# A change to a kernel

A Trainium2 kernel in raw Bass. Each change is traced through the code before it is run; then its result is given, and at the end why.

## The inputs

From the reference program:

~~~python
D_MODEL = 2048
BATCH = 1
SEQ = 256
DEPTH = 1
ML_HEADS = 8
ML_QK_DIM = D_MODEL // 2 // ML_HEADS
ML_V_DIM = D_MODEL // ML_HEADS
ML_QK_WIDTH = ML_HEADS * ML_QK_DIM
ML_WIDTH = ML_HEADS * ML_V_DIM
GATE_SOFTCAP = 15.0
DN_HEADS = 16
DN_HEAD_DIM = D_MODEL // DN_HEADS
DN_WIDTH = DN_HEADS * DN_HEAD_DIM
CONV_WIDTH = 4
CHUNK = 64
NORM_EPS = 1e-6
IN_SIZES = (ML_QK_WIDTH, ML_QK_WIDTH, ML_WIDTH, ML_WIDTH, ML_WIDTH, ML_HEADS, ML_HEADS,
            3 * DN_WIDTH, DN_WIDTH, DN_HEADS, DN_HEADS,
            D_MODEL, D_MODEL)
IN_DIM = sum(IN_SIZES)
OUT_DIM = ML_WIDTH + DN_WIDTH
GRID_W = 64
CTX_LEN = 256
MIX_WIDTH = D_MODEL
DA_HEADS = 8
DA_QK_DIM = 64
DA_V_DIM = 2 * DA_QK_DIM
DA_WIDTH = DA_HEADS * DA_V_DIM
NA_HEADS = 8
NA_HEAD_DIM = 128
NA_WIDTH = NA_HEADS * NA_HEAD_DIM
NA_WIN_ROWS = 8
NA_WIN_COLS = 16
Q_BLOCK = 128
ROPE_BASE = 10000.0
SUBLN_EPS = 1e-5
IN_COLS = 4 * DA_WIDTH + 4 * NA_WIDTH
NA_OFF = 4 * DA_WIDTH
_drawn_inputs = setup_inputs
def setup_inputs(seed=0):
    out = dict(first_inputs(seed))
    for name, value in second_inputs(seed + 1).items():
        if name != "x":
            out[name + "_2"] = value
    return out
def setup_inputs(seed=0):
    import zlib
    import numpy as np
    out = dict(_drawn_inputs(seed))
    spreads = {}
    factors = {'ml_i_bias': 8.0,
     'ml_norm_w': 8.0,
     'dn_norm_w': 4.661,
     'norm_g_2': 8.0,
     'b_mod_2': 4.325,
     'lam_q1_2': 64.0,
     'lam_k1_2': 64.0,
     'lam_q2_2': 6.157,
     'lam_k2_2': 5.509,
     'subln_g_2': 36.472,
     'rpb_2': 8.0,
     'final_g_2': 8.449}
    for name, (base, spread) in spreads.items():
        noise = np.random.default_rng([zlib.crc32(name.encode()), seed]).standard_normal(out[name].shape)
        drawn = base * np.exp(spread * noise) if base else spread * noise
        out[name] = __import__('jax').numpy.asarray(drawn.astype(out[name].dtype))
    for name, factor in factors.items():
        out[name] = (out[name] * factor).astype(out[name].dtype)
    return out
~~~

## The kernel

This version passes the check below. Parts that the changes do not touch are left out, as marked.

~~~python
from collections import namedtuple
from contextlib import ExitStack
import concourse.bass as bass
from concourse import mybir
F32 = mybir.dt.float32
F32R = mybir.dt.float32r
ALU = mybir.AluOpType
ACT = mybir.ActivationFunctionType
AX = mybir.AxisListType.X
T = 256
D = 2048
KT = D // 128
NEG = -1.0e30
KB = 1024
NW, MLW, NG, CV, CC, BM, DNW, SUB, CONV, VCOLS = 0, 16, 32, 48, 64, 80, 128, 129, 130, 322
NR, NH, AHEAD = 5, 5, 3
Unit = namedtuple("Unit", "kind n w row col mode src")
def unit_table():
# ... lines 19 to 25 stand in the diff
        t.append(Unit("gb", n, "w_in", 0, 18480 + 512 * n, "tok", "u"))
        t.append(Unit("yb", n, "w_out", KT, 512 * n, "tok", "h"))
    for half in range(2):
        t.append(Unit("mlq", half, "w_in", 0, 512 * half, "ch", "u"))
        t.append(Unit("mlk", half, "w_in", 0, 1024 + 512 * half, "ch", "u"))
        for m in (2 * half, 2 * half + 1):
            t.append(Unit("mlv", m, "w_in", 0, 2048 + 512 * m, "tok", "u"))
    for half in range(2):
        for n in (2 * half, 2 * half + 1):
            t.append(Unit("mlo", n, "w_in", 0, 4096 + 512 * n, "tok", "u"))
        for n in (2 * half, 2 * half + 1):
            t.append(Unit("mlz", n, "w_in", 0, 6144 + 512 * n, "tok", "u"))
    for n in range(4):
        t.append(Unit("ga", n, "w_in", 0, 16432 + 512 * n, "tok", "u"))
    for n in range(4):
        t.append(Unit("ya", n, "w_out", 0, 512 * n, "tok", "h"))
    for kind, col, mode in (("kaC", 1024, "two"), ("vaC", 2048, "tok"), ("vbC", 6144, "tok"), ("kbC", 5120, "two")):
        for m in range(2):
            t.append(Unit(kind, m, "w_in2", 0, col + 512 * m, mode, "u"))
    for kind, col, mode in (("kaX", 1024, "two"), ("vaX", 2048, "tok"), ("qa", 0, "two"), ("kbX", 5120, "two"),
                            ("vbX", 6144, "tok"), ("qb", 4096, "two"), ("sa", 3072, "tok"), ("sb", 7168, "tok")):
        for m in range(2):
            t.append(Unit(kind, m, "w_in2", 0, col + 512 * m, mode, "h"))
    for n in range(4):
        t.append(Unit("out", n, "w_out2", 0, 512 * n, "tok", "o"))
    return t
UNITS = unit_table()
NUMBER = {(u.kind, u.n): k for k, u in enumerate(UNITS)}
SLOTS = [(k, i) for k in range(len(UNITS)) for i in range(8)]
_a, _b = NUMBER["out", 0], NUMBER["out", 1]
# ... lines 56 to 58 left out
USES = [(k, h) for k, u in enumerate(UNITS) for h in range(2 if u.mode == "two" else 1)]
USE = {use: q for q, use in enumerate(USES)}
LAST = {k: s for s, (k, i) in enumerate(SLOTS) if i == 7}
def end(kind, n):
    return LAST[NUMBER[kind, n]]
class Steps:
    def __init__(self, sem, steps):
        self.sem, self.place, self.count = sem, {s: i for i, s in enumerate(steps)}, 0
        assert len(self.place) == len(steps)
    def at(self, step, k=0):
        return self.sem, k * len(self.place) + self.place[step] + 1
    def inc(self, step, k=0):
        self.count += 1
        assert self.at(step, k)[1] == self.count, (step, k, self.count)
        return self.sem, 1
# ... lines 74 to 99 left out
def timetable():
    plan = {s / 2: [] for s in range(-2, 2 * NS)}
    def steps(stage, first, count, rate=1.0):
        for k in range(count):
            plan[first + int(k / rate)].append(stage)
    def at(stage, first, slots):
        for k in slots:
            plan[first + k].append(stage)
# ... lines 108 to 111 left out
    for n in range(4):
        at(("mask", n), end("qkv", 3 * n + 2), MASK if n else FIRST_MASK)
        at(("exp", n), end("qkv", 3 * n + 2), EXP if n else FIRST_EXP)
        for stage, slots in (("scores", SCORES), ("decayed", DECAYED), ("diagonal", DIAGONAL), ("blocks", BLOCKS),
# ... lines 116 to 118 left out
            at((stage, n), end("qkv", 3 * n + 2), slots)
    for k in range(12):
        at(("cv", k), end("qkv", k), CONVS if k % 3 < 2 else CONVS[:6] if k > 2 else (1, 2, 3, 4, 5, 6.5, 7))
    at("hb", end("dnz", 3), HB)
# ... lines 123 to 125 left out
    steps("mlrow", end("mlk", 0), 1)
    for half in range(2):
        at(("ml", half), end("mlv", 2 * half + 1), ML)
        at(("mln", half), end("mlv", 2 * half + 1), (20,))
    at("ha", end("mlz", 3), HA)
    at("lam", end("mlz", 3), LAM)
    steps("ctx", end("ga", 3), 1)
    steps("ctx", end("ga", 3) + 6, 3)
    steps("ctx", end("ga", 3) + 9, 9)
    for n in range(4):
        at(("yae", n), end("ya", n), (0, 1, 2, 3, 4) if n < 3 else (0, 1, 1, 2, 3))
    at("h1", end("ya", 3), H1)
    at("hx", end("ya", 3), HX)
    for k, (kind, m) in enumerate((("kaX", 0), ("kaX", 1), ("qa", 0), ("qa", 1))):
        at(("rope", k), end(kind, m), ROPE if k < 3 else ROPE3)
    at("atta", end("qa", 1), ATTA)
    at("attan", end("qa", 1), (38,))
    at("attb", end("qb", 1), ATTB)
    at("oa", end("sa", 1), OA_)
    at("ob", end("sb", 1), OB_)
    at("row", 0, (end("ga", 3) + 2, end("qb", 1) + 30))
    return plan
PLAN = timetable()
def take_turns(stages, s):
    for name in PLAN[s]:
        if name in stages:
            next(stages[name], None)
def hybrid_program(nc, A, out):
    with ExitStack() as ctx:
        def sb(name, shape, dt=F32):
            return ctx.enter_context(nc.sbuf_tensor(name, shape, dt))
        def overlay(nbytes, *alts):
# ... lines 158 to 168 left out
            ctx.enter_context(nc.sbuf_tensor("region_" + alts[0][0][0], [128, nbytes // 4], F32))
# ... lines 170 to 216 left out
        U = overlay(32 * KB,
                    [("uHL", [128, 2, KT, T], F32R)],
                    [("kTaX", [128, 8, T], F32), ("vaX", [128, 2, 1024], F32),
                     ("kTbX", [128, 8, T], F32), ("vbX", [128, 2, 1024], F32)],
                    [("oaH", [128, 8, T], F32R), ("oaL", [128, 8, T], F32R),
                     ("obH", [128, 8, T], F32R), ("obL", [128, 8, T], F32R)])
        R = overlay(80 * KB + 64,
                    [("qk", [128, 8, T], F32), ("vv", [128, 4, T], F32),
                     ("yth", [128, 2, 4, T], F32),
# ... lines 226 to 229 left out
                     ("sq0", [128, 4, T], F32), ("OB", [128, 2, D], F32)],
# ... lines 231 to 234 left out
                    [("hHL", [128, 2, KT, T], F32R), pad("p2", 16),
                     ("thb", [128, 2, 512], F32), ("tmp", [128, 2, 512], F32), pad("p3", 8), ("p3b", [128, 16], F32),
                     ("yacc", [128, 2, D], F32)],
                    [("qT", [128, 8, T], F32), ("kT", [128, 8, T], F32), ("vml", [128, 2, 8, 257], F32),
                     ("hA", [128, 2, D], F32),
                     ("mth", [128, 2, 512], F32), ("mtmp", [128, 2, 512], F32),
                     ("Em", [128, 2, 384], F32), ("PTm", [128, 2, 384], F32)],
                    [pad("p4", 32), ("hres", [128, 2, D], F32), ("p4b", [128, 16], F32),
                     ("tha", [128, 2, D], F32)],
                    [pad("p5", 32), ("OA", [128, 2, 1024], F32), ("qT2", [128, 8, T], F32),
                     ("kTaC", [128, 8, T], F32), ("vaC", [128, 2, 1024], F32),
                     ("kTbC", [128, 8, T], F32), ("vbC", [128, 2, 1024], F32)],
                    [pad("p6", 48), ("OB2", [128, 2, 1024], F32), ("SGb", [128, 2, 1024], F32),
                     ("xhat", [128, 2, D], F32)],
                    [("hfin", [128, 2, D], F32), ("res", [128, 2, D], F32), ("WX0", [128, 2, 2, 512], F32R),
                     ("WX1", [128, 2, 2, 512], F32R), pad("p7", 16), ("growb", [128, D], F32),
# ... lines 251 to 257 stand in the diff
                    [("fw", [128, D], F32)],
                    [("E1", [128, 512], F32), ("E2", [128, 512], F32), ("att", [128, 2, 512], F32),
                     ("aT", [128, 2, 512], F32), ("bias", [128, 4, 256], F32)],
                    [("fg", [128, D], F32)])
        uHL, hHL = U["uHL"], R["hHL"]
        uH, uL, hH, hL = uHL[:, 0], uHL[:, 1], hHL[:, 0], hHL[:, 1]
        oaH, oaL, obH, obL = (U[n] for n in ("oaH", "oaL", "obH", "obL"))
        kTaX, vaX, kTbX, vbX = (U[n] for n in ("kTaX", "vaX", "kTbX", "vbX"))
# ... lines 266 to 271 stand in the diff
        qT, kT, vml, hA, mth, mtmp, Em, PTm = (R[n] for n in ("qT", "kT", "vml", "hA", "mth", "mtmp", "Em", "PTm"))
        hres, tha = R["hres"], R["tha"]
        OA, qT2, kTaC, vaC, kTbC, vbC = (R[n] for n in ("OA", "qT2", "kTaC", "vaC", "kTbC", "vbC"))
        OB2, SGb, xhat = R["OB2"], R["SGb"], R["xhat"]
        hfin, res, growb = R["hfin"], R["res"], R["growb"]
        WX = [R[f"WX{k}"] for k in range(3)]
        macc, macT, cin, fw = Z["macc"], Z["macT"], Z["cin"], Z["fw"]
        wmr = tuple(tuple(w[:, k, :] for k in range(2)) for w in (Z["wm0"], Z["wm1"])) + ((wm2[:, :], C["wm3"][:, :]),)
        E1, E2, att, aT, bias = (Z[n] for n in ("E1", "E2", "att", "aT", "bias"))
        fg = Z["fg"]
        zth = yth[:, 0, :, :].rearrange("p (a b) t -> p a (b t)", a=2)
        ztmp = yth[:, 1, :, :].rearrange("p (a b) t -> p a (b t)", a=2)
        GB = [ctx.enter_context(nc.psum_tensor(f"GB{i}", [128, 512], F32)) for i in range(4)]
# ... lines 285 to 289 left out
        weights = {n: A[k].rearrange("a (kt p) c -> p (a kt) c", p=128) for n, k in (
            ("w_in", "w_in"), ("w_out", "w_out"), ("w_in2", "w_in_2"), ("w_out2", "w_out_2"), ("w_mod", "w_mod_2"))}
# ... lines 292 to 294 left out
        mul, add, sub, mx, mn = ALU.mult, ALU.add, ALU.subtract, ALU.max, ALU.min
# ... lines 296 to 301 left out
        def half(bank, j):
            return bank[:, 256 * j:256 * j + 256]
        def sem(name):
            return ctx.enter_context(nc.semaphore(name))
        def steps(name, *names):
            return Steps(sem(name), names)
# ... lines 308 to 310 left out
        mask_in, unit_in, cos_in, sin_in, nmask_in, lam_in = (
            sem(n + "_in") for n in ("mask", "unit", "cos", "sin", "nmask", "lam"))
# ... lines 313 to 315 left out
        cin_in, x2_in, fw_in, fg_in, h1_in = (sem(n + "_in") for n in ("cin", "x2", "fw", "fg", "h1"))
# ... lines 317 to 323 left out
        slot = steps("slot", "mm")
        last_pe = steps("last_pe", "mm")
# ... lines 326 to 343 left out
        def turn_act(e, base, H, pairs, scale, shift, *free):
            for k in range(pairs):
# ... lines 346 to 349 left out
                for j in range(2):
                    c = 2 * k + j
                    a = e.activation(H[:, c, :], half(SB[k % 4], j), ACT.Identity, scale=scale(c),
# ... lines 353 to 355 left out
        def turn_dve(e, base, H, L, pairs, scale, shift):
            for k in range(pairs):
                e.wait_ge(*tr_act.at("h", base + k))
                if shift:
                    if k:
                        e.wait_ge(*tr_dve.at("l", base + k - 1))
                    for j in range(2):
                        c = 2 * k + j
                        v = e.tensor_scalar(half(tsc, j), half(SB[k % 4], j), scale(c), shift(c), mul, add)
                    v.then_inc(*tr_dve.inc("k", base + k))
                    e.wait_ge(*tr_dve.at("k", base + k))
                    for j in range(2):
                        c = 2 * k + j
                        v = e.tensor_tensor(L[:, c, :], half(tsc, j), f32(H[:, c, :]), sub)
                    v.then_inc(*tr_dve.inc("l", base + k))
                else:
                    for j, name in enumerate(("k", "l")):
                        c = 2 * k + j
                        e.scalar_tensor_tensor(out=L[:, c, :], in0=half(SB[k % 4], j), scalar=scale(c),
# ... lines 375 to 389 left out
        def gates_pe(e, bank):
# ... lines 391 to 394 left out
            for k in range(KT):
                for n, a in enumerate((uH, uL)):
# ... lines 397 to 417 left out
        def gates_act(e):
            e.wait_ge(wsm_in, 16)
            e.wait_ge(*zero.at("H"))
            for k in range(2):
                e.activation(spread(wsH, k), dense(wsm, k), ACT.Copy).then_inc(*g_act.inc(f"H{k}"))
# ... lines 423 to 425 left out
            e.activation(rw[:, SS, :], SB[0][:, 0:256], ACT.Copy).then_inc(*g_act.inc("c"))
# ... lines 427 to 431 left out
            e.activation(rw[BG, GB_, :], rw[BG, WW, :], ACT.Copy).then_inc(*g_act.inc("gb"))
            e.wait_ge(*g_act.at("t"))
            e.activation(rw[FG, IP, :], rw[IG, TT, :], ACT.Copy, scale=15.0).then_inc(*g_act.inc("ip"))
# ... lines 435 to 546 left out
        def newton_dve(e, says, o, v, w, root, half=""):
            e.wait_ge(*root)
            e.reciprocal(o, o).then_inc(*says.inc("inv" + half))
            e.wait_ge(*says.at("inv" + half))
            e.scalar_tensor_tensor(out=w, in0=o, scalar=-0.5, in1=o, op0=mul, op1=mul).then_inc(*says.inc("w2" + half))
            e.wait_ge(*says.at("w2" + half))
            e.tensor_tensor(w, w, v, mul).then_inc(*says.inc("wv" + half))
            e.wait_ge(*says.at("wv" + half))
            e.scalar_tensor_tensor(out=o, in0=w, scalar=1.5, in1=o, op0=add, op1=mul).then_inc(*says.inc("rstd" + half))
# ... lines 556 to 569 left out
        def scaled_act(e, c):
            e.activation(xin[:, 1, XPARTS[c]], xin[:, 1, XPARTS[c]], ACT.Copy, scale=st[:, 5:6]).then_inc(*nx_act.inc("x1" + c))
# ... lines 572 to 584 left out
            e.wait_ge(*nx_dve.at("rstd"))
        cond_act = steps("cond_act", "e")
        cond_dve = steps("cond_dve", "a", "r", "s")
        def condition_act(e):
            e.activation(csil[:, :], vcol[:, CV:CV + 32], ACT.Exp, scale=-1.0).then_inc(*cond_act.inc("e"))
            yield
        def condition_dve(e):
            yield
            e.wait_ge(*cond_act.at("e"))
            e.tensor_scalar(csil[:, :], csil[:, :], 1.0, None, add).then_inc(*cond_dve.inc("a"))
            e.wait_ge(*cond_dve.at("a"))
            e.reciprocal(csil[:, :], csil[:, :]).then_inc(*cond_dve.inc("r"))
# ... lines 597 to 602 stand in the diff
        l2_dve = steps("l2_dve", *(x + h for h in "02" for x in "seibn"))
        qk_pe, qp_dve = steps("qk_pe", "k1", "k3"), steps("qp_dve", "p0", "p1", "p2", "p3")
        qv_pe, qv_act = steps("qv_pe", "t0", "t1"), steps("qv_act", "v0", "v1")
        qn_act, qn_dve = steps("qn_act", "d"), steps("qn_dve", "b")
        qx_dve = steps("qx_dve", "x02", "x", "xt13", "xt")
        qd_pe = steps("qd_pe", "y5", "z5", "y6", "z6", "w", "r", "u", "o0", "o1")
        qe_dve, qe_act = steps("qe_dve", "ea", "eb"), steps("qe_act", "E")
        qs_act = steps("qs_act", *(f"s{i}{h}" for i in range(2) for h in range(4)))
        qs_pool = steps("qs_pool", "e", "m", "v", "r")
        qd_act = steps("qd_act", "y5", "z5", "y6", "z6", "W")
        qd_dve = steps("qd_dve", "U", "R", "U2", "o0", "o1")
        qd_pool = steps("qd_pool", "unit", *[f"{x}{k}" for k in range(31) for x in "ma"])
# ... lines 615 to 631 stand in the diff
                yield
            e.wait_ge(*cv_dve.at("33", r))
            e.activation(th, y, ACT.Tanh).then_inc(*cv_act.inc("t", r))
            yield
            if kind == 0:
                yield
                e.wait_ge(*cv_dve.at("dst", r))
                if n:
                    e.wait_ge(*l2_pe.at("s", n - 1))
                e.activation(sq0[:, :, :], taken(kind, n), ACT.Square).then_inc(*l2_act.inc("sq", n))
                yield
                yield
                e.wait_ge(*l2_pe.at("s", n))
                e.activation(ssq[:, n, :, :], SB[3][:, 0:8].rearrange("p (i h) -> p i h", i=2), ACT.Identity,
                             bias=eps[:, 0:1]).then_inc(*l2_act.inc("ss", n))
# ... lines 647 to 653 stand in the diff
                if j == 0:
                    e.wait_ge(*cv_act.at("y", r))
# ... lines 656 to 662 stand in the diff
            if r == 2:
                yield
            e.wait_ge(*cv_act.at("t", r))
            if n and kind < 2:
                e.wait_ge(*qp_dve.at("p3", n - 1))
            elif n:
                e.wait_ge(*qv_pe.at("t1", n - 1))
            e.scalar_tensor_tensor(out=taken(kind, n), in0=th, scalar=1.0, in1=y, op0=add,
                                   op1=mul).then_inc(*cv_dve.inc("dst", r))
            yield
        def conv_pe(e, bank, r):
# ... lines 674 to 694 left out
        def scores_pe(e, bank, n):
            for h in range(4):
                if h == 0:
                    e.wait_ge(*cv_dve.at("dst", 3 * n + 1))
# ... lines 699 to 703 left out
                m = e.matmul(half(SB[2], h % 2), qk[:, 4 + h, 128:256], qk[:, h::4, 128:256], start=True, stop=True,
# ... lines 705 to 708 left out
        def decayed_dve(e, n):
            sc = 128.0 ** -0.5
            for h in range(4):
                a, b = SB[SCORE_BANKS[h]], half(SB[2], h % 2)
# ... lines 713 to 716 left out
                if h % 2 == 0:
                    hs = slice(h, h + 2)
                    for g in (h, h + 1):
                        for i, s in enumerate((SB[SCORE_BANKS[g]][:, 256:384], half(SB[2], g % 2)[:, 128:256])):
# ... lines 721 to 746 left out
        def diagonal_act(e, n):
# ... lines 748 to 750 left out
            for b in range(4):
                q = slice(32 * b, 32 * b + 32)
                a = e.activation(NTd[q, :, :].rearrange("p (h c) r -> p h c r", c=2),
                                 NT[q, :, :].rearrange("p h (c t) -> p h c t", c=2)[:, :, :, q], ACT.Copy)
            a.then_inc(*qn_act.inc("d", n))
            yield
        def values_pe(e, bank, n):
            e.wait_ge(*cv_dve.at("dst", 3 * n + 2))
# ... lines 759 to 764 left out
        def values_of_act(e, n):
            for i in range(2):
# ... lines 767 to 771 left out
                for h in range(4):
                    a = e.activation(vt[:, i, h], SB[1 + i][:, 128 * h:128 * h + 128], ACT.Copy, scale=kinv[:, n, i, h:h + 1])
                a.then_inc(*qv_act.inc(f"v{i}", n))
            yield
        def quad_pe(e, bank, n):
# ... lines 777 to 831 left out
            claim(e, bank, 2, qd_dve.at("U2", n))
# ... lines 833 to 842 left out
            e.wait_ge(*qd_dve.at("U2", n))
            claim(e, bank, 0, qd_dve.at("o1", n))
            for h in range(4):
                o = SB[0][:, 128 * h:128 * h + 128]
                e.matmul(o, PT[:, h, 128:256], U1[:, h, :], start=True, stop=False, skip_group_check=True)
                m = e.matmul(o, PT[:, h, 256:384], U2[:, h, :], start=False, stop=True, skip_group_check=True)
# ... lines 849 to 859 left out
        def quad_act(e, n):
            e.wait_ge(*qd_pe.at("y5", n))
            for B in range(2):
                q = slice(64 * B + 32, 64 * B + 64)
                a = e.activation(Y5[q, :, :], SB[B][q, 0:256], ACT.Copy)
# ... lines 865 to 867 left out
            e.activation(X[32:64, :, 0:32], SB[2][32:64, 0:256].rearrange("p (m c) -> p m c", m=8), ACT.Copy)
            for B in range(2):
                q = slice(64 * B, 64 * B + 32)
                a = e.activation(XT[q, :, 64 * B + 32:64 * B + 64], SB[2 + B][q, 0:256].rearrange("p (m c) -> p m c", m=8),
                                 ACT.Copy)
# ... lines 873 to 875 left out
            e.activation(Y6[64:128, :, :], SB[0][64:128, :], ACT.Copy).then_inc(*qd_act.inc("y6", n))
            yield
            e.wait_ge(*qd_pe.at("z6", n))
            for b in range(2):
                a = e.activation(XT[0:64, 4 * b:4 * b + 4, 64:128], SB[1 + b][0:64, 0:256].rearrange("p (m c) -> p m c", m=4),
                                 ACT.Copy)
# ... lines 882 to 884 left out
            e.activation(W1, four(SB[0]), ACT.Copy).then_inc(*qd_act.inc("W", n))
# ... lines 886 to 925 left out
        def quad_dve(e, n):
# ... lines 927 to 938 left out
            e.tensor_tensor(U2[:, :, :], four(SB[2]), be[1], mul).then_inc(*qd_dve.inc("U2", n))
# ... lines 940 to 944 left out
        def blocks_dve(e, n):
# ... lines 946 to 948 left out
            e.transpose(NB[:, :, :].rearrange("p k r -> p r k"),
                        NTd[:, :, :].rearrange("p m r -> p r m").unsqueeze(3).to_broadcast([128, 32, 8, 4]),
# ... lines 951 to 963 left out
        def substitute_pool(e, n):
# ... lines 965 to 970 left out
            e.tensor_copy(XB[:, :, :], unit_cols[:, :, :]).then_inc(*qd_pool.inc("unit", n))
            e.wait_ge(*qd_pool.at("unit", n))
# ... lines 973 to 987 left out
        def dnz_act(e, n, banks):
            if n:
                e.wait_ge(*dz_dve.at("b1", n - 1))
            else:
                e.wait_ge(*cv_dve.at("dst", 11))
# ... lines 993 to 1024 left out
        ML = {(kind, m): k for k, (kind, m) in enumerate(
            (u.kind, u.n) for u in UNITS if u.kind in ("mlq", "mlk", "mlv"))}
# ... lines 1027 to 1034 left out
        def ml_copy_act(e, kind, m, banks):
            e.activation(ml_to(kind, m, 0), banks[0][:, :].rearrange("p (h c) -> p h c", h=2),
                         ACT.Copy).then_inc(*ml_act.inc("c", ML[kind, m]))
# ... lines 1038 to 1140 left out
        MG = [(u.kind, u.n) for u in UNITS if u.kind in ("mlo", "mlz")]
# ... lines 1142 to 1217 left out
        def modulate_pool(e):
            def load(n):
# ... lines 1220 to 1223 left out
                if n % 3 < 2:
                    e.dma_start(Z[f"wm{n % 3}"][:, :, :], w).then_inc(wm_in[n % 3], 16)
# ... lines 1226 to 1340 left out
        def context_pe(e, bank):
            for _ in range(4):
                yield
            yield from turn_pe(e, bank, TCTX, cin, 8, {0: (cx_dve.at("x1"),)})
            yield
        ga_act = steps("ga_act", "t0", "t1")
        ya_act, ya_dve = steps("ya_act", "q0", "q1"), steps("ya_dve", "a0", "b0", "c0", "a1", "b1", "c1")
        def gate_a_act(e, n, banks):
            for i in range(2):
                e.activation(tha[:, i, 512 * n:512 * n + 512], banks[i][:, :], ACT.Tanh,
                             scale=0.5).then_inc(*ga_act.inc(f"t{i}", n))
        def gate_a_pool(e):
# ... lines 1353 to 1359 stand in the diff
                    e.wait_ge(*slot.at("mm", end("ya", n)))
                    if n == 0:
                        e.wait_ge(x2_in, 16)
                        e.wait_ge(*ga_act.at("t1", 3))
                e.scalar_tensor_tensor(out=tha[:, i, s], in0=tha[:, i, s], scalar=1.0, in1=banks[i][:, :], op0=add,
                                       op1=mul).then_inc(*ya_dve.inc(f"a{i}", n))
                e.wait_ge(*ya_dve.at(f"a{i}", n))
                e.tensor_tensor(tha[:, i, s], tha[:, i, s], yacc[:, i, s], add).then_inc(*ya_dve.inc(f"b{i}", n))
                e.wait_ge(*ya_dve.at(f"b{i}", n))
                e.scalar_tensor_tensor(out=hres[:, i, s], in0=tha[:, i, s], scalar=0.5, in1=hres[:, i, s], op0=mul,
                                       op1=add).then_inc(*ya_dve.inc(f"c{i}", n))
                yield
# ... lines 1372 to 1430 left out
            e.wait_ge(*h1_act.at("ln2"))
            e.activation(st[:, 50:52], st[:, 50:52], ACT.Exp, scale=-0.5).then_inc(*h1_act.inc("rs2"))
            yield
        def h1_spill_pool(e):
            for _ in range(5):
                yield
            for i in range(2):
                e.wait_ge(*h1_dve.at(f"y{i}"))
                e.dma_start(h1d[:, i, :], hres[:, i, :]).then_inc(spilled[i], 16)
                yield
                yield
# ... lines 1442 to 1448 stand in the diff
            if (kind, m) in (("kaC", 0), ("vaC", 0)):
                e.wait_ge(*ya_act.at("q1", 3))
            elif (kind, m) in (("kbC", 0), ("vbC", 0)):
                e.wait_ge(*tr_pe.at("t", THX + 7))
            elif (kind, m) == ("qa", 0):
                e.wait_ge(spilled[0], 16)
                e.wait_ge(spilled[1], 16)
                e.wait_ge(*h1_dve.at("x1"))
            elif (kind, m) == ("qb", 0):
                e.wait_ge(*aa_pe.at("s15"))
        def values_act(e, kind, m, banks):
            kc_wait(e, kind, m)
            e.activation(kc_to[kind][:, 0, 512 * m:512 * m + 512], banks[0][:, :],
                         ACT.Copy).then_inc(*kv_act.inc("c", KV[kind, m]))
# ... lines 1463 to 1465 left out
        def keys_act(e, kind, m, h, banks):
            if h == 0:
                kc_wait(e, kind, m)
            for j in range(2):
                a = e.activation(kc_to[kind][:, 4 * m + 2 * h + j, :], half(banks[j], 1), ACT.Copy)
            a.then_inc(*ks_act.inc(f"h{h}", KS[kind, m]))
        def keys_dve(e, kind, m, h, banks):
            e.wait_ge(*ks_act.at(f"h{h}", KS[kind, m]))
            for j in range(2):
                d = kc_to[kind][:, 4 * m + 2 * h + j, :]
                v = e.tensor_tensor(d, half(banks[j], 0), d, add)
            v.then_inc(*ks_dve.inc(f"h{h}", KS[kind, m]))
        rp_dve = steps("rp_dve", "x", "s", "c", "r")
        ROPE = (("kaX", 0), ("kaX", 1), ("qa", 0), ("qa", 1))
        def rope_dve(e, k):
# ... lines 1481 to 1487 left out
            e.wait_ge(*ks_dve.at("h1", KS[kind, m]))
# ... lines 1489 to 1509 left out
        def attend_a_pe(e, bank):
            for n in range(18):
# ... lines 1512 to 1532 left out
                if n < 16:
                    h, i = ITEMS[n]
                    for j in range(2):
                        claim(e, bank, j, aa_act.at(f"e{j}.{n}"))
                        for c in range(2):
                            m = e.matmul(half(SB[j], c), qT2[64 * j:64 * j + 64, h, 128 * i:128 * i + 128],
# ... lines 1539 to 1542 left out
        def attend_a_act(e):
            for n in range(18):
                if 1 <= n <= 16:
                    e.wait_ge(*aa_pe.at(f"t{n - 1}"))
                    e.activation(aT[:, (n - 1) % 2, :], SB[2][:, :], ACT.Copy).then_inc(*aa_act.inc(f"aT{n - 1}"))
# ... lines 1548 to 1610 left out
        def attend_b_pe(e, bank):
            for n in range(18):
                if n == 0:
                    e.wait_ge(*ks_dve.at("h1", KS["qb", 1]))
# ... lines 1615 to 1631 left out
                if n < 16:
                    h, i = ITEMS[n]
                    claim(e, bank, n % 2, ab_dve.at(f"c{n}"))
                    for c in range(2):
                        m = e.matmul(half(SB[n % 2], c), qT2[:, h, 128 * i:128 * i + 128], (kTbX, kTbC)[c][:, h, :],
# ... lines 1637 to 1639 left out
        def attend_b_act(e):
            for n in range(18):
                if 1 <= n <= 16:
                    e.wait_ge(*ab_pe.at(f"t{n - 1}"))
                    e.activation(aT[:, (n - 1) % 2, :], SB[2][:, :], ACT.Copy).then_inc(*ab_act.inc(f"aT{n - 1}"))
                if n >= 2:
# ... lines 1646 to 1648 left out
                    e.activation(OB2[:, i, 128 * h:128 * h + 128], SB[3][:, 0:128], ACT.Copy,
# ... lines 1650 to 1656 left out
        def attend_b_dve(e):
            e.wait_ge(nmask_in, 16)
            for n in range(18):
                if n < 16:
# ... lines 1661 to 1667 left out
                    e.scalar_tensor_tensor(out=s[:, 0:256], in0=half(SB[n % 2], 0), scalar=128.0 ** -0.5, in1=bn, op0=mul,
                                           op1=add).then_inc(*ab_dve.inc(f"k{n}"))
                    e.tensor_scalar(s[:, 256:512], half(SB[n % 2], 1), 128.0 ** -0.5, None, mul).then_inc(*ab_dve.inc(f"c{n}"))
# ... lines 1671 to 1713 left out
        def silu_b_pool(e):
            e.wait_ge(*slot.at("mm", end("sb", 1)))
# ... lines 1716 to 1762 left out
        def out_dve(e, n, banks):
# ... lines 1764 to 1767 left out
            e.wait_ge(*slot.at("mm", end("out", n)))
# ... lines 1769 to 1792 left out
        def last_act(e):
# ... lines 1794 to 1800 left out
            e.activation(res[:, 0, :], res[:, 0, :], ACT.Copy, scale=st[:, 61:62]).then_inc(*fin_act.inc("y0"))
# ... lines 1802 to 1808 left out
            e.activation(res[:, 1, YACT], res[:, 1, YACT], ACT.Copy, scale=st[:, 63:64]).then_inc(*fin_act.inc("y1"))
        def last_dve(e):
            variance_dve(e, 0, 4)
            root_dve(e, 0)
            bank = pair(len(UNITS) - 1)[1]
            e.wait_ge(*last_pe.at("mm"))
# ... lines 1815 to 1836 left out
        def split_act(e, s):
            if NS - 6 <= s < NS - 3:
                e.wait_ge(*tr_pe.at("t", TOB + 3))
            elif s >= NH:
                e.wait_ge(*slot.at("mm", s - (NH if s < NS - 6 else 8)))
            e.wait_ge(raw_in[s % NR], 16 * (s // NR + 1))
            e.activation(place(s)[0][:, :, :], raw[s % NR][:, :, :], ACT.Copy).then_inc(*wh.inc("WH", s))
        def split_dve(e, s):
            e.wait_ge(*wh.at("WH", s))
            high, low = place(s)
            e.tensor_tensor(low[:, :, :], raw[s % NR][:, :, :], f32(high[:, :, :]), sub).then_inc(*wl.inc("WL", s))
        def split_until(s):
            return 1 if s < 0 else min(NS, s + min(AHEAD, s + 1) + 1 + min(2, max(0, s - (NS - 11))))
        def new_splits(s):
            return range(split_until(s - 1), split_until(s))
        def pair(u, h=0):
            q = USE[u, h] % 2
            return GB[2 * q:2 * q + 2]
# ... lines 1855 to 1860 stand in the diff
                return [ml_act.at("c", ML[k, n]), ml_dve.at("c", ML[k, n])]
            if (k, n) in KV:
                return [kv_act.at("c", KV[k, n]), kv_dve.at("c", KV[k, n])]
            return [{"qkv": lambda: cv_dve.at("33", n), "dnz": lambda: dz_dve.at("a1", n),
                     "gb": lambda: gb_act.at("t1", n), "yb": lambda: yb_dve.at("y1", n),
                     "mlo": lambda: mg_act.at("t1", MG.index((k, n))), "mlz": lambda: mz_dve.at("a1", n),
                     "ga": lambda: ga_act.at("t1", n), "ya": lambda: ya_dve.at("a1", n),
                     "sa": lambda: sa_dve.at("a1", n), "sb": lambda: sb_dve.at("a1", n),
                     "out": lambda: of_dve.at("a1", n)}[k]()]
        def arrived(kind, n, i):
            return {("qkv", 0): tr_dve.at("l", TU + i),
                    ("yb", 0): tr_dve.at("l", THB + 7), ("ya", 0): tr_dve.at("l", THA + 7),
                    ("kaC", 0): tr_dve.at("l", TCTX + 7), ("kaX", 0): tr_dve.at("l", THX + 7),
                    ("out", 0): tr_dve.at("l", (TOA if i < 4 else TOB) + 3)}[kind, n]
        def moving(unit, k):
            if unit.src == "u":
                return uH, uL, k
            if unit.src == "h":
                return hH, hL, k
            return (oaH, oaL, k) if k < 8 else (obH, obL, k - 8)
        def product_pe(e, s, stages):
            u, i = SLOTS[s]
            unit, last_unit = UNITS[u], u == len(UNITS) - 1
            h = i // 4 if unit.mode == "two" else 0
            banks = pair(u, h)
            if i == 4 * h and USE[u, h] >= 2:
                for mark in drained(USE[u, h] - 2):
                    e.wait_ge(*mark)
            if (unit.kind, unit.n) == ("qkv", 0) or (i == 0 and (unit.kind, unit.n) in (
                    ("yb", 0), ("ya", 0), ("kaC", 0), ("kaX", 0))) or ((unit.kind, unit.n) == ("out", 0) and i in (0, 4)):
# ... lines 1891 to 1897 stand in the diff
                m = channels_pe(e, unit, s, banks, stages)
            m.then_inc(*slot.inc("mm", s))
            if s == NS - 1:
                for i in range(8):
                    m = tokens_pe(e, unit, NS - 8 + i, banks, (1,), {})
                m.then_inc(*last_pe.inc("mm"))
        def tokens_pe(e, unit, s, banks, halves, stages):
            i, (wh_, wl_) = SLOTS[s][1], place(s)
            for k in range(2):
                if k:
                    take_turns(stages, s - 0.5)
                H, L, c = moving(unit, 2 * i + k)
                for n, (x, w) in enumerate(((H, wh_), (L, wh_), (H, wl_))):
                    for j in halves:
                        m = e.matmul(banks[j][:, :], x[:, c, 128 * j:128 * j + 128], w[:, k, :],
# ... lines 1913 to 1923 stand in the diff
                             skip_group_check=True)
                for j in range(2):
                    m = e.matmul(half(banks[j], 0), low[:, k, 128 * j:128 * j + 128], x[:, 0, c, :], start=False, stop=c == KT - 1,
                                 skip_group_check=True)
            return m
        def channels_pe(e, unit, s, banks, stages):
            i, (wh_, wl_) = SLOTS[s][1], place(s)
            for k in range(2):
                if k:
                    take_turns(stages, s - 0.5)
                H, L, c = moving(unit, 2 * i + k)
                for n, (x, w) in enumerate(((H, wh_), (L, wh_), (H, wl_))):
                    for j in range(4):
                        m = e.matmul(half(banks[j // 2], j % 2), w[:, k, 128 * j:128 * j + 128], x[:, c, :],
                                     start=i == 0 and k == 0 and n == 0 and j % 2 == 0, stop=i == 7 and k == 1 and n == 2,
                                     skip_group_check=True)
            return m
        def product_act(e, s):
            u, i = SLOTS[s]
# ... lines 1943 to 1949 stand in the diff
            banks = pair(u)
            if k in ("qkv", "yb", "ya", "out"):
                return
            e.wait_ge(*slot.at("mm", s))
            if k == "dnz":
                dnz_act(e, n, banks)
            elif k == "gb":
                gate_b_act(e, n, banks)
            elif k in ("mlq", "mlk", "mlv"):
                ml_copy_act(e, k, n, banks)
            elif k in ("mlo", "mlz"):
                ml_gate_act(e, k, n, banks)
            elif k == "ga":
                gate_a_act(e, n, banks)
            elif k == "sa":
                silu_a_act(e, n, banks)
            elif k == "sb":
                silu_b_act(e, n, banks)
            else:
                values_act(e, k, n, banks)
        def product_dve(e, s):
# ... lines 1971 to 1977 stand in the diff
            banks = pair(u)
            if k in ("qkv", "gb", "ya", "ga"):
                return
            if k not in ("dnz", "mlo", "mlz", "sa", "sb"):
                e.wait_ge(*slot.at("mm", s))
            if k == "dnz":
                dnz_dve(e, n, banks)
            elif k == "yb":
                out_b_dve(e, n, banks)
            elif k in ("mlq", "mlk", "mlv"):
                ml_copy_dve(e, k, n, banks)
# ... lines 1989 to 2002 left out
        def _(e):
# ... lines 2004 to 2008 left out
            for s in range(NS):
                u, i = SLOTS[s]
                unit = UNITS[u]
                if s >= NR:
                    e.wait_ge(*wl.at("WL", s - NR))
                if unit.mode == "two":
                    r, c = unit.row + 4 * (i % 4), unit.col + 256 * (i // 4)
                    e.dma_start(raw[s % NR][:, :, :].rearrange("p k (a c) -> p (k a) c", a=2),
                                weights[unit.w][:, r:r + 4, c:c + 256]).then_inc(raw_in[s % NR], 16)
                else:
                    r = unit.row + 2 * i
                    e.dma_start(raw[s % NR][:, :, :],
                                weights[unit.w][:, r:r + 2, unit.col:unit.col + 512]).then_inc(raw_in[s % NR], 16)
# ... lines 2022 to 2028 left out
        def _(e):
# ... lines 2030 to 2036 left out
            stages = {"u": turn_act(e, TU, uH, 8, lambda c: col(NW + c), None), "gates": gates_act(e),
                      "cond": condition_act(e), "hb": turn_act(e, THB, hH, 8, lambda c: col(DNW), None),
                      "ha": turn_act(e, THA, hH, 8, lambda c: col(MLW + c), None), "lam": lambda_act(e),
                      "ctx": context_act(e), "h1": h1_norm_act(e),
# ... lines 2041 to 2051 left out
            take_turns(stages, -1)
            for s in range(NS):
# ... lines 2054 to 2058 left out
                if SLOTS[s][1] == 7 and UNITS[SLOTS[s][0]].kind == "out" and s < NS - 1:
                    out_act(e, UNITS[SLOTS[s][0]].n)
                take_turns(stages, s)
                take_turns(stages, s + 0.5)
            last_act(e)
        @block.vector
        def _(e):
# ... lines 2066 to 2073 left out
            stages = {"u": turn_dve(e, TU, uH, uL, 8, lambda c: col(NW + c), None), "gates": gates_dve(e),
                      "cond": condition_dve(e), "hb": turn_dve(e, THB, hH, hL, 8, lambda c: col(DNW), None),
                      "ha": turn_dve(e, THA, hH, hL, 8, lambda c: col(MLW + c), None), "lam": lambda_dve(e),
                      "mod": modulate_dve(e), "ctx": context_dve(e), "h1": h1_norm_dve(e),
# ... lines 2078 to 2089 left out
            take_turns(stages, -1)
            scaled_dve(e, "c")
            for s in range(NS):
# ... lines 2093 to 2097 left out
                take_turns(stages, s)
                take_turns(stages, s + 0.5)
            last_dve(e)
        @block.gpsimd
        def _(e):
# ... lines 2103 to 2113 left out
            stages = {"mod": modulate_pool(e), "ctx": context_pool(e), "h1": h1_spill_pool(e), "attb": attend_b_pool(e),
# ... lines 2115 to 2122 left out
            take_turns(stages, -1)
            for s in range(NS):
                if s == end("ga", 0):
                    gate_a_pool(e)
                if s == end("sb", 1):
                    silu_b_pool(e)
                take_turns(stages, s)
                take_turns(stages, s + 0.5)
        @block.tensor
        def _(e):
# ... lines 2133 to 2148 left out
            take_turns(stages, -1)
            for s in range(NS):
                product_pe(e, s, stages)
                take_turns(stages, s)
            take_turns(stages, NS - 0.5)
def _constants(np):
# ... lines 2155 to 2159 left out
    unit = (np.arange(32)[None, None, :] == 4 * np.arange(8)[None, :, None] + g).astype(f)
# ... lines 2161 to 2172 left out
    return dict(c_ident=ident, c_mask0=mask0, c_unit=unit, c_fold=fold, c_cos=cosT, c_sin=sinT, c_nmask=nmask)
def kernel(**inputs):
# ... lines 2175 to 2179 left out
    cols = lambda v, n: v.reshape(n, 128).T
    arrays = {k: a[k] for k in ("x", "w_in", "w_out", "final_norm_w", "ctx_2", "w_mod_2", "w_in_2", "w_out_2",
# ... lines 2182 to 2197 left out
    small = np.concatenate([a["w_in"][0][:, 8192:8208], a["w_in"][0][:, 16400:16432]], axis=1)
# ... lines 2199 to 2203 left out
    out = nc.dram_tensor("out_0", (1, T, D), F32, kind="ExternalOutput").ap()
# ... lines 2205 to 2207 left out
~~~

## The check

Each version is built for the chip and then run in the instruction-level simulator with its race detector on. The run must end, and the outputs must be finite and agree with the reference within bounds. A version can fail by a data race, a semaphore race, a deadlock, NaN or inf, wrong values, a read of memory that it has not written, or a refusal by the build. The simulator fills memory that was never written with NaN and refuses most reads of bytes that still belong to an earlier tile. The race detector takes semaphore waits and drains, with what follows from them, as order. Queue order serves between TensorE's matmuls and transposes, except in the row-tile case below; on another engine it does not order a compute instruction's write after an earlier compute instruction's read, whatever the distance. It also counts as data races, when nothing orders them, two engines on one PSUM bank and 32-partition quadrant, reads included; two matmuls from different row tiles of one tiling mode into one bank and quadrant; and two Pool instructions in which different Q7 cores both read or both write the same 16 partitions, the cores being counted from each operand's start partition. A wait on an engine's compute instruction covers its earlier compute instructions. Most reads of SBUF or PSUM bytes last written under another tensor's name are refused, padding included.

## Change 1, to the kernel above

~~~diff
--- before.py
+++ after.py
@@ -19,7 +19,7 @@
     t = []
     for n in range(4):
         for kind in range(3):
-            t.append(Unit("qkv", 3 * n + kind, "w_in", 0, 8208 + 2048 * kind + 512 * n, "ch", "u"))
+            t.append(Unit("qkv", 3 * n + kind, "w_in", 0, 8208 + 2048 * kind + 512 * n, "two" if n + kind else "ch", "u"))
     for n in range(4):
         t.append(Unit("dnz", n, "w_in", 0, 14352 + 512 * n, "tok", "u"))
     for n in range(4):
@@ -251,7 +251,7 @@
                      ("WX2", [128, 2, 2, 512], F32R)])
         Z = overlay(16 * KB,
                     [("W1", [128, 4, 128], F32), ("U1", [128, 4, 128], F32), ("R2", [128, 4, 128], F32),
-                     ("U2", [128, 4, 128], F32), ("NTd", [128, 8, 32], F32)],
+                     ("U2", [128, 4, 128], F32), ("NTd", [128, 8, 32], F32), ("zz", [128, 4, T], F32)],
                     [("wm0", [128, 2, 512], F32), ("wm1", [128, 2, 512], F32), ("macc", [128, 2, 512], F32),
                      ("macT", [128, 2, 512], F32)],
                     [("cin", [128, 2, D], F32)],
@@ -266,6 +266,7 @@
         qk, vv, yth, E, PT, NT, NB = (R[n] for n in ("qk", "vv", "yth", "E", "PT", "NT", "NB"))
         X, XT, XB, TB, Y6, vt, OB = (R[n] for n in ("X", "XT", "XB", "TB", "Y6", "vt", "OB"))
         sq0 = R["sq0"]
+        zz = Z["zz"]
         W1, U1, R2, U2, NTd = (Z[n][:, :, :] for n in ("W1", "U1", "R2", "U2", "NTd"))
         s_junk, wsm, wsH, rw, xin = (R[n] for n in ("s_junk", "wsm", "wsH", "rw", "xin"))
         thb, yacc = R["thb"], R["yacc"]
@@ -597,6 +598,7 @@
             e.wait_ge(*cond_dve.at("r"))
             e.tensor_tensor(csil[:, :], csil[:, :], vcol[:, CV:CV + 32], mul).then_inc(*cond_dve.inc("s"))
             yield
+        z_act, z_dve = steps("z_act", "h0", "h1"), steps("z_dve", "h0", "h1")
         cv_act = steps("cv_act", "y", "t")
         cv_dve = steps("cv_dve", *[f"{j}{sh}" for j in range(4) for sh in (1, 2, 3)], "dst")
         l2_pe, l2_act, l2_pool = steps("l2_pe", "s"), steps("l2_act", "sq", "ss"), steps("l2_pool", "f0", "f2")
@@ -615,17 +617,32 @@
         rowG_in, rowM_in = sem("rowG_in"), [sem(f"rowM_in{b}") for b in range(2)]
         def taken(kind, n):
             return vv[:, :, :] if kind == 2 else qk[:, 4 * kind:4 * kind + 4, :]
+        def convolved(r, j):
+            return zz[:, j, :] if r else half(GB[j // 2], j % 2)
+        def low_halves_act(e, r, h, banks):
+            if r > 1:
+                e.wait_ge(*cv_dve.at(f"{2 * h + 1}3", r - 1))
+            for j in range(2):
+                a = e.activation(zz[:, 2 * h + j, :], half(banks[j], 1), ACT.Copy)
+            a.then_inc(*z_act.inc(f"h{h}", r - 1))
+        def halves_added_dve(e, r, h, banks):
+            e.wait_ge(*z_act.at(f"h{h}", r - 1))
+            for j in range(2):
+                v = e.tensor_tensor(zz[:, 2 * h + j, :], half(banks[j], 0), zz[:, 2 * h + j, :], add)
+            v.then_inc(*z_dve.inc(f"h{h}", r - 1))
         def conv_act(e, r):
             n, kind = divmod(r, 3)
-            banks = GB[2 * (r % 2):2 * (r % 2) + 2]
             y, th = yth[:, 0], yth[:, 1]
-            e.wait_ge(*slot.at("mm", end("qkv", r)))
+            if r:
+                e.wait_ge(*z_dve.at("h1", r - 1))
+            else:
+                e.wait_ge(*slot.at("mm", end("qkv", r)))
             if r == 0:
                 e.wait_ge(*init.at("taps"))
             else:
                 e.wait_ge(*cv_dve.at("dst", r - 1))
             for j in range(4):
-                a = e.activation(y[:, j, :], half(banks[j // 2], j % 2), ACT.Identity,
+                a = e.activation(y[:, j, :], convolved(r, j), ACT.Identity,
                                  scale=col(CONV + 144 + 16 * kind + 4 * n + j), bias=0.0)
             a.then_inc(*cv_act.inc("y", r))
             for _ in range(4 if r != 2 else 5):
@@ -647,7 +664,6 @@
                 yield
         def conv_dve(e, r):
             n, kind = divmod(r, 3)
-            banks = GB[2 * (r % 2):2 * (r % 2) + 2]
             y, th = yth[:, 0], yth[:, 1]
             yield
             for j in range(4):
@@ -656,7 +672,7 @@
                 for sh in (1, 2, 3):
                     if sh > 1:
                         e.wait_ge(*cv_dve.at(f"{j}{sh - 1}", r))
-                    e.scalar_tensor_tensor(out=y[:, j, sh:], in0=half(banks[j // 2], j % 2)[:, 0:256 - sh],
+                    e.scalar_tensor_tensor(out=y[:, j, sh:], in0=convolved(r, j)[:, 0:256 - sh],
                                            scalar=col(CONV + 48 * (3 - sh) + 16 * kind + 4 * n + j), in1=y[:, j, sh:],
                                            op0=mul, op1=add).then_inc(*cv_dve.inc(f"{j}{sh}", r))
                 yield
@@ -1353,7 +1369,7 @@
             e.wait_ge(*tr_pe.at("t", THA + 7))
             e.dma_start(hres[:, :, :], x_rows).then_inc(x2_in, 16)
         def out_a_dve(e, n):
-            banks = GB[2 * (n % 2):2 * (n % 2) + 2]
+            banks = pair(NUMBER["ya", n])
             s = slice(512 * n, 512 * n + 512)
             for i in range(2):
                 if i == 0:
@@ -1442,7 +1458,7 @@
         kv_act, kv_dve = steps("kv_act", "c"), steps("kv_dve", "c")
         ks_act, ks_dve = steps("ks_act", "h0", "h1"), steps("ks_dve", "h0", "h1")
         KV = {(u.kind, u.n): k for k, u in enumerate(u for u in UNITS if u.kind in ("vaC", "vbC", "vaX", "vbX"))}
-        KS = {(u.kind, u.n): k for k, u in enumerate(u for u in UNITS if u.mode == "two")}
+        KS = {(u.kind, u.n): k for k, u in enumerate(u for u in UNITS if u.mode == "two" and u.kind != "qkv")}
         kc_to = {"kaC": kTaC, "vaC": vaC, "kbC": kTbC, "vbC": vbC, "kaX": kTaX, "vaX": vaX, "qa": qT2, "kbX": kTbX,
                  "vbX": vbX, "qb": qT2}
         def kc_wait(e, kind, m):
@@ -1855,6 +1871,8 @@
         def drained(q):
             u, h = USES[q]
             k, n = UNITS[u].kind, UNITS[u].n
+            if UNITS[u].mode == "two" and k == "qkv":
+                return [z_dve.at(f"h{h}", n - 1)]
             if UNITS[u].mode == "two":
                 return [ks_dve.at(f"h{h}", KS[k, n])]
             if k in ("mlq", "mlk", "mlv"):
@@ -1891,7 +1909,7 @@
                 e.wait_ge(*arrived(unit.kind, unit.n, i))
             e.wait_ge(*wl.at("WL", s))
             if unit.mode == "two":
-                m = halves_pe(e, unit, s, banks)
+                m = halves_pe(e, unit, s, banks, stages)
             elif unit.mode == "tok":
                 m = tokens_pe(e, unit, s, banks, (0,) if last_unit else (0, 1), stages)
             else:
@@ -1913,11 +1931,13 @@
                                      start=i == 0 and k == 0 and n == 0, stop=i == 7 and k == 1 and n == 2,
                                      skip_group_check=True)
             return m
-        def halves_pe(e, unit, s, banks):
+        def halves_pe(e, unit, s, banks, stages):
             i = SLOTS[s][1] % 4
             high, low = (w[:, :, :].rearrange("p k (a c) -> p (k a) c", a=2) for w in place(s))
             x = uHL if unit.src == "u" else hHL
             for k in range(4):
+                if k == 2:
+                    take_turns(stages, s - 0.5)
                 c = 4 * i + k
                 for j in range(2):
                     e.matmul(banks[j][:, :], high[:, k, 128 * j:128 * j + 128], x[:, :, c, :], start=c == 0, stop=False,
@@ -1943,7 +1963,7 @@
             k, n = UNITS[u].kind, UNITS[u].n
             if UNITS[u].mode == "two" and i in (3, 7):
                 e.wait_ge(*slot.at("mm", s))
-                keys_act(e, k, n, i // 4, pair(u, i // 4))
+                (low_halves_act(e, n, i // 4, pair(u, i // 4)) if k == "qkv" else keys_act(e, k, n, i // 4, pair(u, i // 4)))
                 return
             if i < 7:
                 return
@@ -1971,7 +1991,7 @@
             u, i = SLOTS[s]
             k, n = UNITS[u].kind, UNITS[u].n
             if UNITS[u].mode == "two" and i in (3, 7):
-                keys_dve(e, k, n, i // 4, pair(u, i // 4))
+                (halves_added_dve(e, n, i // 4, pair(u, i // 4)) if k == "qkv" else keys_dve(e, k, n, i // 4, pair(u, i // 4)))
                 return
             if i < 7:
                 return
~~~

### Trace

1. The hunks, in order.
- `unit_table`: qkv units r=1..11 become mode "two", and r=0 stays "ch". This shifts `USES`, `USE` and the parity in `pair`.
- Overlay Z, first alternative: gains `zz` [128,4,T] F32, bound as `zz = Z["zz"]`.
- New semaphores `z_act` and `z_dve`, with steps h0 and h1.
- New `convolved`, `low_halves_act` and `halves_added_dve`, touching `zz`, GB, `cv_dve` and the new semaphores.
- `conv_act` and `conv_dve` read `convolved(r, j)`. `conv_act` waits on `z_dve` h1 when r>0.
- `out_a_dve` takes its banks from `pair`.
- `KS` excludes qkv, and `drained` gains a qkv branch.
- `halves_pe` gains `take_turns(stages, s - 0.5)` at k==2.
- `product_act` and `product_dve` dispatch the new functions at i=3 and i=7.

2. Space. Does `zz` fit in Z? W1, U1, R2 and U2 take 2048 B each, 8192 in all. NTd takes 8·32·4 = 1024 and `zz` takes 4·256·4 = 4096. The total is 13312 of 16384, with `zz` at bytes 9216..13312. It fits and overlaps no tensor of its own alternative.

3. Aliasing. Does `zz` clash with another alternative? Its bytes lie under `macc` (8192..12288) and `macT` (12288..16384), and also under `cin`, `fw` and `aT`/`bias`. `zz` is live from slot 11 to shortly after slot 95. "ctx" starts at `end("ga", 3)` and attention later still. The timetable entry for "mod" and its waits are left out. Under its own name, `zz[:, 2h+j]` is fully written by the ACT Copy in `low_halves_act` before the DVE add reads it.

4. Bank parity. Unit 0 is use 0. Unit r≥1 has uses 2r−1 (h0, odd, GB2/3) and 2r (h1, even, GB0/1). Unit 11 has uses 21 and 22, so dnz 0 moves from use 12 to use 23 and every later parity flips. Consumers using `pair(u)` follow. `out_a_dve` was a printed consumer with a hard-coded parity, and it is changed. `last_dve` uses `pair`. `convolved(0, j)` reads GB0/1, which matches use 0. The printed consumers agree.

5. Values. `halves_pe` multiplies `high` against `x[:, :, c, :]`, so xH lands in half 0 and xL in half 1, and it adds `low`·xH into half 0. The DMA column is `unit.col + 256 * (i // 4)`, so bank j of half h holds channels 256h+128j, which is `zz[:, 2 * h + j]`. That equals the old index j. `start=c == 0` covers the whole bank. The three products are all summed.

6. PE reuse of banks.
- Use 1 (r=1, h0, slot 8) has no drain wait, being the first use of GB2/3.
- Use 2 (slot 12) waits on `drained(0)`, which is `cv_dve.at("33", 0)`. That follows `cv_act` y, so both readers of GB0/1 are finished.
- Use 3 (slot 16) waits on `z_dve` h0 with k=0, and use 23 waits on `z_dve` h0 with k=10.
- Use 24 waits on `z_dve` h1 with k=10.

Each `z_dve` step follows its `z_act` step, so ACT and DVE never share a bank at once. The counts run h0, h1 for k=0..10, giving 1..22 in order, which satisfies the assert in `inc`.

7. Is the wait at slot 12 reachable? For k=0 the cv turns are at (1,2,3,4,5,6.5,7) after slot 7, that is turns 8, 9, 10, 11, 12, 13.5 and 14. `conv_dve` yields first (turn 8), then does j=0..3 at turns 9, 10, 11 and 12. So "33" is issued at DVE turn 12.

Ahead of it in DVE's queue sit `halves_added_dve` at slot 11, which needs only slot 11, and the splits `new_splits(12)`. With `split_until(s)` = s+4, `new_splits(12)` is split 15. `split_act(15)` waits on slot 10, so it is free. Other stages in turns up to 12 (u, gates) depend on PE turns whose placement is left out. PE emits turns up to 11 before the wait. No cycle shows in the printed lines.

8. Write-after-read on `zz`, for r≥2. `low_halves_act` h0 at slot end(r−1)+4 waits on `cv_dve` "13" of r−1. `CONVS` is left out. If it resembles (1,2,3,…), j=1 is issued at about end+3, and j=3 at about end+5, before h1 at end+8.

On ACT the wait for "13" at slot end+4 needs `cv_act` y(r−1), issued at the first turn. On DVE, j=1 needs only earlier items. If it fell at turn end+4, `halves_added_dve` at that slot would stand ahead of it and wait on ACT, forming a cycle. In the old code "33" had to precede PE slot end+9 only, so a later placement was allowed. For k=1 and k=2 (`CONVS`, or the printed tuple for k=2) the printed tuple puts j=1 at +3, which is safe. `CONVS` cannot be confirmed.

9. Does the "13" wait cover all readers? DVE's reads of `zz[:, 0:2]` come no later than "13", and a wait covers earlier instructions. ACT's own read in `conv_act` is covered through "13" ← `cv_act` y. The DVE add of r−1 precedes "13" on the same queue. For h1, "33" covers j=2 and j=3. For r=1 there is no earlier use of `zz`.

10. Read-after-write on `zz`. `conv_act` waits on `z_dve` h1, which covers h0, and `conv_dve` waits on `cv_act` y. For r=1, `z_dve` h1 is issued at slot 15 and `conv_act` runs at a turn after 15, assuming `product_dve` precedes the turns. The removed `slot` wait is implied through `z_act`. The DVE add has one PSUM input and one SBUF input, which the Trainium skill, page "PSUM — Partial Sum Buffer", allows.

11. Half-slot turns on PE. `channels_pe` called `take_turns(stages, s - 0.5)` once per slot, and the new call in `halves_pe` keeps that for qkv. It also now fires in the ka, kb, qa and qb units, where it did not fire before. Entries at half slots there were previously skipped on PE.

Active stages in those slots include h1, hx, rope and atta. If any has a half-slot entry and a PE generator, PE now advances one extra step early, which risks a cycle. `H1`, `HX`, `ROPE` and `ATTA` are left out. A generator that must complete would have needed every turn in the passing code unless spare turns exist, so such entries with PE work are unlikely. The stage matmuls use SB banks, not the open GB groups.

12. Weighing. The riskiest new access is ACT's overwrite of `zz` while the previous convolution reads it. It is closed by `e.wait_ge(*cv_dve.at(f"{2 * h + 1}3", r - 1))`. The open points are a queue cycle through `CONVS` or through the slot-12 wait, and the start of "mod" over Z, all resting on unseen lines. No printed line yields a fault, so the forecast is a pass, with deadlock as the next most likely outcome.

Verdict before the run: it passes the check (chance of passing: 66 in 100).

### Result

The version passed the check. It also gave the right result on a Trainium2 chip.

## Why change 1 passed

A near version failed with a data race:

~~~text
PsumBankConflict: PSUM bank conflict (core 0): DVE READ(GB0) and the earlier PE WRITE(GB0) both use PSUM bank 0, partitions 0-31, and nothing orders them: the earlier instruction is PE instruction #5783 and engine DVE is only synchronized with PE instructions through #5772.
Prior Instruction I-15693 :  PE Matmult out=[dt.float32@GB0_set:[[512, 128], [1, 512]]] in=[dt.float32r@WL0_set+512:[[1024, 128], [1, 512]], dt.float32r@hHL_set+256:[[8192, 128], [1, 128]]] start_tensor_calc=False stop_tensor_calc=False tile_size=(128, 128) tile_position=(0, 0) 
[cut]
~~~

From that version to this one:

~~~diff
--- before.py
+++ after.py
@@ -1370,5 +1370,5 @@
             e.dma_start(hres[:, :, :], x_rows).then_inc(x2_in, 16)
         def out_a_dve(e, n):
-            banks = GB[2 * (n % 2):2 * (n % 2) + 2]
+            banks = pair(NUMBER["ya", n])
             s = slice(512 * n, 512 * n + 512)
             for i in range(2):
~~~

The change gives eleven qkv units two uses each, and `pair` picks banks by `USE[u, h] % 2`. In the old kernel the 44 units before ya had one use each. Unit ya n was use 44+n, so `GB[2 * (n % 2):2 * (n % 2) + 2]` matched by arithmetic alone. Now ya n is use 55+n, so PE writes ya 0 into GB2/3 and ya 1 into GB0/1. `banks = pair(NUMBER["ya", n])` makes `out_a_dve` read the pair PE filled, which `slot.at("mm", end("ya", n))` orders before the read and `drained` (`ya_dve.at("a1", n)`) guards against reuse.

The near version kept the old line. For n=0, DVE waits on PE only through the end of ya 0 and reads GB0, while PE starts ya 1 (use 56) there with use 54, ga 3, as its only drain wait. The message shows a DVE read of GB0 against a matmul with an `hHL` operand. The message does not name the unit, but its operands fit ya 1: `WL0_set+512` with `hHL_set+256` is the `(H, wl_)` product at k=1, c=1, j=0, the eleventh matmul of a unit's first slot in `tokens_pe`, and #5783 is eleven past #5772, the last PE instruction that DVE is synchronized with.

The deciding rule comes from the code: a consumer must read the banks that `pair` gives the producer. The conflict rule is in the message, and the Trainium skill, page "PSUM — Partial Sum Buffer", says two engines on one bank and quadrant raise an error and read wrong data. The near version on a chip: not run.

The trace in hindsight. Step 4 decided it: it counted dnz 0 moving from use 12 to use 23, saw the parity flip, and found `out_a_dve` moved to `pair`.

Step 7 is false: "For k=0 the cv turns are at (1,2,3,4,5,6.5,7)". `k % 3 < 2` sends k=0 to `CONVS`, which is left out, and only k=2 gets that tuple. Its turn 12 for "33" therefore has no printed basis.

Step 3 is false in one name: `fw` is [128, D] F32, 8192 bytes, and ends before `zz` starts at byte 9216, so `zz` does not lie under it.

Steps 3, 7, 8, 10 and 11 rested on left-out lines or a guess. The pass settles their doubts: no cycle through `CONVS`, the slot-12 wait or the new half-slot turns, and no clash over Z.

To carry over. When a change alters how many uses an alternating PSUM schedule hands out, recount the parity for every later unit, and check each consumer that computes its banks from its own index instead of the producer's function.
